# A change to a kernel

A Trainium2 kernel in Tile for eight cores. Each change is traced through the code before it is run; then its result is given, and at the end why.

## The inputs

From the reference program:

~~~python
D_MODEL = 1024
BATCH = 1
SEQ = 512
DEPTH = 2
GRID_W = 64
CTX_LEN = 256
ROPE_THETA = 10000.0
NORM_EPS = 1e-6
NEG_INF = -1e30
BLOCK = 128
WINDOW = 128
A_HEADS = 8
A_KV_HEADS = 2
A_HEAD_DIM = 64
B_HEADS = 4
B_QK_DIM = 64
B_V_DIM = 2 * B_QK_DIM
A_Q_W = A_HEADS * A_HEAD_DIM
A_KV_W = A_KV_HEADS * A_HEAD_DIM
B_QK_W = B_HEADS * 2 * B_QK_DIM
B_V_W = B_HEADS * B_V_DIM
AB_Q_W = A_Q_W + B_QK_W
AB_IN_W = AB_Q_W + 2 * A_KV_W + B_QK_W + B_V_W
AB_OUT_W = A_Q_W + B_V_W
C_HEADS = 16
C_Q_LORA = 384
C_KV_LORA = 256
C_NOPE = 64
C_ROPE = 32
C_V = 64
C_IN_W = C_Q_LORA + C_KV_LORA + C_ROPE
C_OUT_W = C_HEADS * C_V
FFN_HIDDEN = ((8 * D_MODEL + 3 * 256 - 1) // (3 * 256)) * 256
N_EVEN = (DEPTH + 1) // 2
N_ODD = DEPTH // 2
F32 = jnp.float32
kernel_name = 'hybrid_dit_swa_diff_mla_prefix'
_drawn_inputs = setup_float32
def setup_float32(seed: int = 0) -> dict:
    key = jax.random.key(0)
    ks = jax.random.split(key, 20)
    def nrm(k, shape, scale):
        return jax.random.normal(k, shape, F32) * scale
    d = D_MODEL
    return {
        'x': nrm(ks[0], (BATCH, SEQ, d), 1.0),
        'c': nrm(ks[1], (BATCH, d), 1.0),
        'ctx': nrm(ks[2], (BATCH, CTX_LEN, d), 1.0),
        'c_ctx': nrm(ks[3], (d,), 1.0),
        'ada_w': nrm(ks[4], (DEPTH, d, 6 * d), 0.5 * d ** -0.5),
        'ada_b': nrm(ks[5], (DEPTH, 6 * d), 0.01),
        'norm_g': 1.0 + nrm(ks[6], (DEPTH, 4, d), 0.05),
        'ffn_w13': nrm(ks[7], (DEPTH, d, 2 * FFN_HIDDEN), d ** -0.5),
        'ffn_w2': nrm(ks[8], (DEPTH, FFN_HIDDEN, d), FFN_HIDDEN ** -0.5),
        'ab_w_in': nrm(ks[9], (N_EVEN, d, AB_IN_W), d ** -0.5),
        'ab_w_out': nrm(ks[10], (N_EVEN, AB_OUT_W, d), AB_OUT_W ** -0.5),
        'ab_sink': nrm(ks[11], (N_EVEN, A_HEADS), 0.5),
        'diff_lambda': nrm(ks[12], (N_EVEN, 4, B_QK_DIM), 0.1),
        'diff_subln_g': 1.0 + nrm(ks[13], (N_EVEN, B_V_DIM), 0.05),
        'mla_w_in': nrm(ks[14], (N_ODD, d, C_IN_W), d ** -0.5),
        'mla_q_norm_g': 1.0 + nrm(ks[15], (N_ODD, C_Q_LORA), 0.05),
        'mla_kv_norm_g': 1.0 + nrm(ks[16], (N_ODD, C_KV_LORA), 0.05),
        'mla_wq_b': nrm(ks[17], (N_ODD, C_Q_LORA, C_HEADS * (C_NOPE + C_ROPE)), C_Q_LORA ** -0.5),
        'mla_wkv_b': nrm(ks[18], (N_ODD, C_KV_LORA, C_HEADS * (C_NOPE + C_V)), C_KV_LORA ** -0.5),
        'mla_w_out': nrm(ks[19], (N_ODD, C_OUT_W, d), C_OUT_W ** -0.5),
    }
def setup_float32(seed=0):
    import zlib
    import numpy as np
    out = dict(_drawn_inputs(seed))
    spreads = {}
    factors = {'ab_sink': 55.296,
     'diff_lambda': 3.827,
     'diff_subln_g': 3.257,
     'mla_q_norm_g': 8.0,
     'mla_kv_norm_g': 3.924}
    for name, (base, spread) in spreads.items():
        noise = np.random.default_rng([zlib.crc32(name.encode()), seed]).standard_normal(out[name].shape)
        drawn = base * np.exp(spread * noise) if base else spread * noise
        out[name] = jnp.asarray(drawn.astype(out[name].dtype))
    for name, factor in factors.items():
        out[name] = (out[name] * factor).astype(out[name].dtype)
    return out
def setup_inputs():
    return {k: jnp.asarray(v).astype(jnp.bfloat16) for k, v in setup_float32(0).items()}
~~~

## The kernel

This version passes the check below. Parts that the changes do not touch are left out, as marked.

~~~python
import math
import numpy as np
import ml_dtypes
import concourse.bass as bass
import concourse.tile as tile
from concourse import mybir
ALL = ("core_a", "core_b", "hbm")
BF = mybir.dt.bfloat16
F32 = mybir.dt.float32
ACTF = mybir.ActivationFunctionType
OP = mybir.AluOpType
AX = mybir.AxisListType
G8 = [list(range(8))]
EPS = 1e-6
LAM_INIT0 = 0.8 - 0.6 * math.exp(-0.3 * 0)
def input_shard_spec():
    return {
        "c": (None, ALL),
        "c_ctx": (ALL,),
        "ada_w": (None, ALL, None),
        "ffn_w2": (None, ALL, None),
        "ab_sink": (None, ALL),
        "mla_wq_b": (None, None, ALL),
        "mla_wkv_b": (None, None, ALL),
    }
def _rot(dim):
    half, quarter = dim // 2, dim // 4
    r = np.zeros((dim, dim), np.float32)
    for b in (0, half):
        for i in range(quarter):
            r[b + i, b + quarter + i] = -1.0
            r[b + quarter + i, b + i] = 1.0
    return r
def _tables(dim):
    half, quarter = dim // 2, dim // 4
    inv = (10000.0 ** (-np.arange(0, half, 2, dtype=np.float32) / half)).astype(np.float32)
    n = np.arange(512)
    row, col = (n // 64).astype(np.float32), (n % 64).astype(np.float32)
    ang = np.zeros((dim, 512), np.float32)
    for b, pos in ((0, row), (half, col)):
        a = pos[None, :] * inv[:, None]
        ang[b:b + quarter] = a
        ang[b + quarter:b + half] = a
    return np.cos(ang), np.sin(ang)
# ... lines 45 to 48 left out
    def put(name, arr, row0=0):
        nonlocal off
        full = np.zeros((128, arr.shape[1]), np.float32)
        full[row0:row0 + arr.shape[0]] = arr
        cols[name] = (off, off + arr.shape[1])
        parts.append(full)
        off += arr.shape[1]
# ... lines 56 to 75 left out
def kernel(tc, ins, outs):
# ... lines 77 to 80 left out
    V, S, P, T = nc.vector, nc.scalar, nc.gpsimd, nc.tensor
    from contextlib import ExitStack
    es = ExitStack()
    with es:
# ... lines 85 to 89 left out
        def w1(shape, dtype=F32):
            n_w1[0] += 1
            return psum.tile(shape, dtype, tag="w1", name=f"w1_{n_w1[0]}")
        def acc():
            n_w1[0] += 1
            return pacc.tile([128, 1024], F32, tag="acc", name=f"acc_{n_w1[0]}")
        def sb(shape, name, dtype=BF, tag=None):
            return pool.tile(shape, dtype, name=name, tag=tag or name)
        K = sb([128, cdata.shape[1]], "K")
        nid = ccols["ident"][1]
        n32 = ccols["rot32"][0]
        on1024 = sb([128, 128], "on1024")
        on128 = sb([128, 128], "on128")
        on384 = sb([128, 128], "on384")
        on256 = sb([128, 128], "on256")
        ones = sb([128, 128], "ones")
        epst = sb([128, 1], "epst", F32)
        V.memset(epst[:], EPS)
        V.memset(ones[:], 1.0)
        cvb = sb([128, 2], "cvb")
        ada_sb = sb([128, 2, 6144], "ada_sb")
# ... lines 111 to 114 left out
        ET = mybir.EngineType
# ... lines 116 to 131 left out
        tok = sb([96, 1024], "tok")
        lamv = sb([128, 4, 64], "lamv")
        snk = sb([128, 1], "snk")
        win = ins["ab_w_in"][0].rearrange("(k p) n -> p k n", p=128)
# ... lines 136 to 139 left out
        def gated(gate, dmas):
            for d in dmas:
                tc.add_manual_dep(d.ins, gate.ins.name,
                                  mybir.DependencyInfo(mybir.DependencyClass.Sync, mybir.DependencyReason.DATA),
                                  reason="keep the DMA queues free for the exchange before this load")
# ... lines 145 to 156 left out
        def load_ffn(l):
            a = sb([128, 8, 704], f"w13_{l}", tag="w13")
            src = ins["ffn_w13"][l].rearrange("(k p) n -> p k n", p=128)
            b = sb([128, 3, 1024], f"w2_{l}", tag="w2")
            w13.append(a)
            w2.append(b)
            return [
                nc.sync.dma_start(out=a[:, :, 0:352], in_=src[:, :, bass.ds(pid * 352, 352)]),
                nc.sync.dma_start(out=a[:, :, 352:704], in_=src[:, :, bass.ds(pid * 352 + 2816, 352)]),
                nc.sync.dma_start(out=b[:, 0:2, :], in_=ins["ffn_w2"][l][0:256].rearrange("(k p) n -> p k n", p=128)),
                nc.sync.dma_start(out=b[0:96, 2, :], in_=ins["ffn_w2"][l][256:352])]
        def load_mid(gate):
            gated(gate, [
                nc.sync.dma_start(out=K[:, n32:], in_=cdram[:, n32:]),
                nc.sync.dma_start(out=ada_sb[:, 0, 2048:6144], in_=ins["ada_w"][0][:, 2048:6144]),
                nc.sync.dma_start(out=ada_sb[:, 1, :], in_=ins["ada_w"][1]),
                nc.sync.dma_start(out=wo[:], in_=ins["ab_w_out"][0].rearrange("(k p) n -> p k n", p=128))] + load_ffn(0))
# ... lines 174 to 179 left out
        def load_late(gate):
            gated(gate, [
                nc.sync.dma_start(out=wmi[:], in_=ins["mla_w_in"][0].rearrange("(k p) n -> p k n", p=128)),
                *[nc.sync.dma_start(out=t[:, :, h * w_:(h + 1) * w_],
                                    in_=ins[src][0].rearrange("(k p) n -> p k n", p=128)[:, :, h * st + c0:h * st + c0 + w_])
                  for t, src, st, c0, w_ in ((wqn, "mla_wq_b", 96, 0, 64), (wqr, "mla_wq_b", 96, 64, 32),
                                             (wkn, "mla_wkv_b", 128, 0, 64), (wvn, "mla_wkv_b", 128, 64, 64))
                  for h in range(2)]])
        def fold_gains():
            for t, g0, nk in ((wqn, 64, 3), (wqr, 64, 3), (wkn, 67, 2), (wvn, 67, 2)):
                V.tensor_tensor(t[:], t[:], gT[:, g0:g0 + nk].unsqueeze(2).to_broadcast([128, nk, t.shape[2]]), OP.mult)
        def kc(name, lo=0, hi=128):
            a, b = ccols[name]
            return K[lo:hi, a:b]
        ident = kc("ident")
        def exchange(pairs, **mode):
            with tc.collective(replica_groups=G8, shared_outs=[d for d, _, _ in pairs], sems=len(pairs)) as cc:
                for (d, s, pat), sem in zip(pairs, cc.sems):
                    inc = cc.remote_dma_broadcast_einops(d, s, remote_sem=sem, **{mode["kind"]: pat})
                    cc.wait_inc(sem, inc, acquire=[d])
        cv = sb([128, 2], "cv", F32)
        th = sb([128, 2], "cth", F32)
        cs = sb([128, 2], "cs")
        V.tensor_copy(cv[:], cvb[:])
        S.activation(th[:], cv[:], ACTF.Exp, scale=-1.0)
        V.tensor_scalar(th[:], th[:], 1.0, None, OP.add)
        V.reciprocal(th[:], th[:])
        V.tensor_tensor(cs[:], cv[:], th[:], OP.mult)
        adaT = sb([128, 96, 2], "adaT", F32)
        adab = sb([128, 96], "adab", F32)
        gT = sb([128, 70], "gT", F32)
        def ada_mm(b0, b1, tag):
            n = b1 - b0
            ps = w1([128, n, 2])
            for i in range(n):
                b = b0 + i
                T.matmul(ps[:, i, :], lhsT=ada_sb[:, b // 48, (b % 48) * 128:(b % 48 + 1) * 128], rhs=cs[:],
                         start=True, stop=True)
            mine = sb([128, n * 2], f"adam{tag}", F32)
            cp = V.tensor_copy(mine[:], ps[:].rearrange("p a b -> p (a b)"))
            every = sb([128, 8, n * 2], f"adae{tag}", F32, tag="hx0")
            exchange([(every[:], mine[:], "R p f -> S p R f")], kind="repeat")
            return every, cp
        def ada_sum(every, b0, b1, tag, e0):
            n = b1 - b0
            tmp = sb([128, n * 2], f"adas{tag}", F32)
            V.tensor_reduce(tmp[:], every[:, :, (b0 - e0) * 2:(b1 - e0) * 2].rearrange("p r f -> p f r"), AX.X, OP.add)
            V.tensor_tensor(adaT[:, b0:b1, :], tmp[:].rearrange("p (a b) -> p a b", b=2),
                            adab[:, b0:b1].unsqueeze(2).to_broadcast([128, n, 2]), OP.add)
        CG, XG = (0, 32, 1), (32, 64, 0)
        X = sb([128, 8, 96], "X", F32)
        def own_tokens():
            xp = w1([128, 8, 96], BF)
            for k in range(8):
                T.transpose(xp[:, k, :], tok[:, k * 128:(k + 1) * 128], ident[0:96, 0:96])
            V.tensor_copy(X[:], xp[:])
        def ada(l, i):
            return adaT[:, l * 48 + i * 8:l * 48 + i * 8 + 8, :]
        def gvec(l, i):
            return gT[:, (l * 4 + i) * 8:(l * 4 + i) * 8 + 8].unsqueeze(2).to_broadcast([128, 8, 2])
        def make_mod(l, norm, scale_i, name):
            t = sb([128, 8, 2], name, F32)
            V.scalar_tensor_tensor(t[:], ada(l, scale_i), 1.0, gvec(l, norm), OP.add, OP.mult)
            return t
        def make_gate(l, norm, gate_i, name):
            t = sb([128, 8, 2], name, F32)
            V.tensor_tensor(t[:], ada(l, gate_i), gvec(l, norm), OP.mult)
            return t
        def bc(col2, j, w):
            return col2[:, :, j:j + 1].to_broadcast([128, 8, w])
        cnt = [0]
        def rsqrt(r, ps, eps_n=1.0):
            S.activation(r, ps, ACTF.Ln, bias=epst[:], scale=eps_n)
            S.activation(r, r, ACTF.Exp, scale=-0.5)
        def rb(r, w, n=8):
            return r.unsqueeze(1).to_broadcast([128, n, w])
        wq0 = nc.sync.dma_start(out=wqk[:, :, 0:64], in_=win[:, :, bass.ds(pid * 64, 64)])
        ev_a, cp_a = ada_mm(0, 16, "a")
        load_qkv(cp_a)
        qT = {u: sb([128, 768], f"q{u}") for u in "AB"}
        kT = {u: sb([128, 768], f"k{u}") for u in "AB"}
        vA = sb([128, 6, 128], "vA")
        vB = sb([128, 6, 128], "vB")
        q2 = [sb([128, 512], f"mq{h}") for h in range(2)]
        k2 = [sb([128, 768], f"mk{h}") for h in range(2)]
        gated(cp_a, [
            nc.gpsimd.dma_start(out=snk[:], in_=ins["ab_sink"][0:1, :].to_broadcast([128, 1])),
            nc.gpsimd.dma_start(out=lamv[:], in_=ins["diff_lambda"][0:1].to_broadcast([128, 4, 64])),
            *[P.memset(t[64:128, :], v_) for u in "AB" for t, v_ in ((qT[u], 0.0), (kT[u], 1.0))], P.memset(vA[:], 1.0),
            P.memset(on1024[:], 1.0 / 1024), P.memset(on128[:], 1.0 / 128), P.memset(on384[:], 1.0),
            P.memset(on256[:], 1.0 / 256),
            *[P.memset(t[h][96:128, :], v_) for h in range(2) for t, v_ in ((q2, 0.0), (k2, 1.0))]])
        hx = sb([128, 8, 512], "hx0")
        hc = sb([128, 8, 256], "hc0", tag="hg0")
        ss = sb([128, 6], "ss", F32)
        rr = sb([128, 6], "rr", F32)
        dg = sb([128, 6, 128], "dg")
        def sumsq(n, eng):
            jk = sb([128, 1024], f"jk{n}", tag=f"part{n % 3}")
            if eng is V:
                V.scalar_tensor_tensor(jk[:], xt[:, n, :], 1.0, xt[:, n, :], OP.mult, OP.mult, accum_out=ss[:, n:n + 1])
            else:
                S.activation(jk[:], xt[:, n, :], ACTF.Square, accum_out=ss[:, n:n + 1])
        def diags(lo, hi):
            S.activation(rr[:, lo:hi], ss[:, lo:hi], ACTF.Ln, bias=epst[:], scale=1.0 / 1024)
            S.activation(rr[:, lo:hi], rr[:, lo:hi], ACTF.Exp, scale=-0.5)
            for n in range(lo, hi):
                V.tensor_scalar(dg[:, n, :], ident, rr[:, n:n + 1], None, OP.mult)
        def normed(dst, lo, hi, j, k, eng):
            ps = w1([128, (hi - lo) * 128])
            for n in range(lo, hi):
                T.matmul(ps[:, (n - lo) * 128:(n - lo + 1) * 128], lhsT=xt[:, n, k * 128:(k + 1) * 128],
                         rhs=dg[:, n, :], start=True, stop=True)
            if eng is S:
                return S.activation(dst[:, k, :], ps[:], ACTF.Identity, scale=mod0[:, k, j:j + 1],
                                    bias=adaT[:, k, j:j + 1])
            return V.tensor_scalar(dst[:, k, :], ps[:], mod0[:, k, j:j + 1], adaT[:, k, j:j + 1], OP.mult, OP.add)
        sumsq(0, S)
        sumsq(1, V)
        gp = w1([128, 96], BF)
        T.transpose(gp[:, 0:96], adab_r[:], ident[0:96, 0:96])
        gp2 = w1([128, 96], BF)
        T.transpose(gp2[:, 0:70], g_r[:], ident[0:70, 0:70])
        sumsq(2, S)
        sumsq(3, V)
        diags(0, 4)
        V.tensor_copy(adab[:], gp[:, 0:96])
        V.tensor_copy(gT[:], gp2[:, 0:70])
        ada_sum(ev_a, 0, 16, "a", 0)
        mod0 = make_mod(0, 0, 1, "mod00")
        aq, ak = acc(), acc()
        for i in range(7):
            T.matmul(aq[:, 0:512], lhsT=xt[:, 0, 0:128], rhs=xt[:, 0, 0:512], start=True, stop=True)
        def qk_mm(k, h, lo, hi):
            for a_, c0 in ((aq, 0), (ak, 128)):
                T.matmul(a_[:, lo:hi], lhsT=wqk[:, k, c0:c0 + 128], rhs=h[:, k, :], start=(k == 0), stop=(k == 7))
# ... lines 316 to 327 left out
        for a_, c0 in ((aq, 0), (ak, 128)):
            raw = sb([128, 512], f"raw{c0}", tag="raw" if c0 == 0 else "qr")
            S.copy(raw[:], a_[:, 0:512])
            raws.append(raw)
        last = None
        for k in range(8):
# ... lines 334 to 337 left out
        load_mid(last)
        for k in (5, 6, 7):
            qk_mm(k, hc, 512, 768)
        prs = []
        for raw in raws:
            pr = w1([128, 512])
            T.matmul(pr[:], lhsT=kc("rot64"), rhs=raw[:], start=True, stop=True)
            prs.append(pr)
        rots = []
        for dst, raw, pr, a_, c0 in ((qT, raws[0], prs[0], aq, 0), (kT, raws[1], prs[1], ak, 128)):
            t1 = sb([128, 512], f"rp1{c0}", tag=f"rp1{c0}")
            t2 = sb([128, 512], f"rp2{c0}", tag=f"rp2{c0}")
            P.tensor_tensor(t1[:], raw[:], kc("cos64"), OP.mult)
            V.tensor_tensor(t2[:], pr[:], kc("sin64"), OP.mult)
            V.tensor_tensor(dst["A"][0:64, 0:512], t1[0:64, :], t2[0:64, :], OP.add)
            S.copy(dst["A"][0:64, 512:768], a_[0:64, 512:768])
            S.copy(dst["B"][0:64, 512:768], a_[64:128, 512:768])
            rots.append((dst["B"][0:64, 0:512], t1, t2))
        for d, t1, t2 in rots:
            V.tensor_tensor(d, t1[64:128, :], t2[64:128, :], OP.add)
        for j in range(6):
            pv = w1([128, 192])
            for k in range(8):
                lt = hx[:, k, j * 128:(j + 1) * 128] if j < 4 else hc[:, k, (j - 4) * 128:(j - 3) * 128]
                T.matmul(pv[:], lhsT=lt, rhs=wv[:, k, :], start=(k == 0), stop=(k == 7))
            S.copy(vA[:, j, 0:64], pv[:, 0:64])
            S.copy(vB[:, j, :], pv[:, 64:192])
        snk32 = sb([128, 1], "snk32", F32)
        V.tensor_copy(snk32[:], snk[:])
        nsnk = sb([128, 1], "nsnk", F32)
        V.tensor_scalar(nsnk[:], snk32[:], -8.0, None, OP.mult)
        snkrow = sb([65, 128], "snkrow")
        P.memset(snkrow[:], 0.0)
        P.memset(snkrow[:, 64:128], 1.0)
        lt = sb([128, 2, 64], "lt", F32)
        V.tensor_tensor(lt[:], lamv[:].rearrange("p (a b) d -> p a b d", b=2)[:, :, 0, :],
                        lamv[:].rearrange("p (a b) d -> p a b d", b=2)[:, :, 1, :], OP.mult)
        ls = sb([128, 2], "ls", F32)
        V.tensor_reduce(ls[:], lt[:], AX.X, OP.add)
        le = sb([128, 2], "le", F32)
        S.activation(le[:], ls[:], ACTF.Exp)
        nlam = sb([128, 1], "nlam", F32)
        V.tensor_tensor(nlam[:], le[:, 1:2], le[:, 0:1], OP.subtract)
        V.tensor_scalar(nlam[:], nlam[:], -LAM_INIT0, None, OP.add)
        sg = sb([128, 1], "sg", F32)
        V.tensor_scalar(sg[:], gT[:, 69:70], 1.0 - LAM_INIT0, None, OP.mult)
        def window(n):
            return max(n - 1, 0), min(n + 1, 3)
        nms = {}
        for u in "AB":
            nms[u] = sb([128, 6, 2], f"nm{u}", F32)
            P.memset(nms[u][:], 3.0e38)
        def max_step(u, i):
            q, kk, nm = qT[u], kT[u], nms[u]
            if i < 4:
                n = i
                lo, hi = window(n) if u == "A" else (0, 3)
                wdt = (hi - lo + 1) * 128
                ps = w1([128, 512])
                side = [b for b in range(lo, hi + 1) if b != n] if u == "A" else []
                for x_, b in enumerate(side):
                    T.matmul(ps[:, (b - lo) * 128:(b - lo + 1) * 128], lhsT=ident,
                             rhs=kc("mge") if b < n else kc("mle"), start=(x_ == 0), stop=False,
                             skip_group_check=True)
                T.matmul(ps[:, 0:wdt], lhsT=q[:, n * 128:(n + 1) * 128], rhs=kk[:, lo * 128:(hi + 1) * 128],
                         start=(not side), stop=True, skip_group_check=bool(side))
                V.tensor_reduce(nm[:, n, 0:1], ps[:, 0:wdt], AX.X, OP.max, negate=True)
            else:
                ps = w1([128, 2, 256])
                for j in range(2):
                    n = (i - 4) * 2 + j
                    T.matmul(ps[:, j, :], lhsT=q[:, n * 128:(n + 1) * 128], rhs=kk[:, 512:768],
                             start=True, stop=True)
                V.tensor_reduce(nm[:, (i - 4) * 2:(i - 4) * 2 + 2, 1:2], ps[:], AX.X, OP.max, negate=True)
        def max_min(u):
            nmb = sb([128, 6], f"nmb{u}")
            nm = nms[u]
            if u == "A":
                nmf = sb([128, 6], f"nmf{u}", F32)
                V.tensor_tensor(nmf[:], nm[:, :, 0], nm[:, :, 1], OP.min)
                V.tensor_scalar(nmb[:], nmf[:], nsnk[:], None, OP.min)
            else:
                V.tensor_tensor(nmb[:], nm[:, :, 0], nm[:, :, 1], OP.min)
            return nmb
        def max_rows(u, nmb):
            q = qT[u]
            pr1 = w1([128, 512])
            for n in range(4):
                T.matmul(pr1[64:65, n * 128:(n + 1) * 128], lhsT=nmb[:, n:n + 1], rhs=ident, start=True, stop=True)
            S.copy(q[64:65, 0:512], pr1[64:65, :])
            pr2 = w1([128, 512])
            for n in range(4, 6):
                T.matmul(pr2[64:65, (n - 4) * 128:(n - 3) * 128], lhsT=nmb[:, n:n + 1], rhs=ident, start=True, stop=True)
            S.copy(q[64:65, 512:768], pr2[64:65, 0:256])
        ptn = [0]
        def inv(o, d):
            S.activation(o, d, ACTF.Ln)
            S.activation(o, o, ACTF.Exp, scale=-1.0)
        def expT(ps, w, scale):
            ptn[0] += 1
            pt = sb([128, 512], f"pt{ptn[0]}", tag=f"pt{ptn[0] % 4}")
            S.activation(pt[:, 0:w], ps, ACTF.Exp, scale=scale)
            return pt
        def scores(u, j, part):
            q, kk = qT[u], kT[u]
            ps = w1([128, 512])
            lo, hi = {"x": (0, 4), "c": (4, 6), "w": (window(j)[0], window(j)[1] + 1) if j < 4 else None}[part]
            wdt = (hi - lo) * 128
            side = [b for b in range(lo, hi) if b != j] if part == "w" else []
            for i, b in enumerate(side):
                T.matmul(ps[:, (b - lo) * 128:(b - lo + 1) * 128], lhsT=ident,
                         rhs=kc("mle") if b > j else kc("mge"), start=(i == 0), stop=False, skip_group_check=True)
            T.matmul(ps[:, 0:wdt], lhsT=kk[:, j * 128:(j + 1) * 128], rhs=q[:, lo * 128:hi * 128],
                     start=not side, stop=True, skip_group_check=bool(side))
            return expT(ps[:, 0:wdt], wdt, 0.125), lo * 128, hi * 128
        def out_mm(o, lhsT, p, start, stop):
            pt, lo, hi = p
            T.matmul(o[:, lo:hi], lhsT=lhsT, rhs=pt[:, 0:hi - lo], start=start, stop=stop, skip_group_check=True)
        def spread(at, o, rec, lo, hi):
            V.tensor_tensor(at[lo:hi, :, 32:96], o[lo:hi, 0:512].rearrange("p (s f) -> p s f", s=8),
                            rec[lo:hi, 0:512].rearrange("p (s f) -> p s f", s=8), OP.mult)
            V.tensor_tensor(at[lo:hi, :, 0:32], o[lo:hi, 512:768].rearrange("p (s f) -> p s f", s=8),
                            rec[lo:hi, 512:768].rearrange("p (s f) -> p s f", s=8), OP.mult)
        for i in range(7):
            max_step("A", i)
        nmbA = max_min("A")
        max_step("B", 0)
        max_step("B", 1)
        max_rows("A", nmbA)
        stA = [(4, "x"), (4, "c"), (5, "c"), (0, "w"), (1, "w"), (2, "w"), (3, "w"), (5, "x")]
        oA = acc()
        psk = sb([65, 768], "psk")
        prev = []
        for i, (j, part) in enumerate(stA):
            p = scores("A", j, part)
            if i < 5:
                max_step("B", i + 2)
            if i == 3:
                S.activation(psk[64:65, :], qT["A"][64:65, :], ACTF.Exp, scale=0.125, bias=snk32[64:65, :])
            if i == 4:
                nmbB = max_min("B")
            if i == 5:
                max_rows("B", nmbB)
                T.matmul(oA[:, 0:512], lhsT=snkrow[64:65, :], rhs=psk[64:65, 0:512], start=False, stop=False,
                         skip_group_check=True)
                T.matmul(oA[:, 512:768], lhsT=snkrow[64:65, :], rhs=psk[64:65, 512:768], start=False, stop=True,
                         skip_group_check=True)
            prev.append((i, j, p))
            if len(prev) > 1:
                i_, j_, p_ = prev.pop(0)
                out_mm(oA, vA[:, j_, :], p_, i_ in (0, 1), False)
        pB = [scores("B", 4, "c"), scores("B", 5, "c")]
        i_, j_, p_ = prev.pop(0)
        out_mm(oA, vA[:, j_, :], p_, False, True)
        atA = sb([64, 8, 96], "atA")
        recA = sb([64, 768], "recA", F32)
        numA = sb([64, 768], "numA", F32, tag="psk2")
        S.activation(recA[:], oA[64:128, 0:768], ACTF.Ln)
        V.tensor_copy(numA[:], oA[0:64, 0:768])
        oB = acc()
        out_mm(oB, vB[:, 4, :], pB[0], True, False)
        out_mm(oB, vB[:, 5, :], pB[1], False, True)
        dB = acc()
        stB = [(0, "x"), (1, "x"), (2, "x"), (3, "x"), (4, "x"), (5, "x")]
        prev = []
        for i, (j, part) in enumerate(stB):
            p = scores("B", j, part)
            if i == 1:
                S.activation(recA[:], recA[:], ACTF.Exp, scale=-1.0)
                spread(atA, numA, recA, 0, 64)
                rA = sb([64, 8, 96], "rA")
                exchange([(rA[:], atA[:], "R p S f -> S p R f")], kind="rearrange")
                out_mm(dB, ones[:], pB[0], True, False)
                out_mm(dB, ones[:], pB[1], False, True)
            prev.append((i, j, p))
            if len(prev) > 1:
                i_, j_, p_ = prev.pop(0)
                out_mm(oB, vB[:, j_, :], p_, i_ == 0, False)
                out_mm(dB, ones[:], p_, i_ == 0, False)
        recB = sb([128, 768], "recB", F32)
        inv(recB[:, 512:768], dB[:, 512:768])
        i_, j_, p_ = prev.pop(0)
        out_mm(dB, ones[:], p_, False, True)
        out_mm(oB, vB[:, j_, :], p_, False, True)
        atB = sb([128, 8, 96], "atB")
        inv(recB[:, 0:512], dB[:, 0:512])
        V.tensor_tensor(atB[:, :, 0:32], oB[:, 512:768].rearrange("p (s f) -> p s f", s=8),
                        recB[:, 512:768].rearrange("p (s f) -> p s f", s=8), OP.mult)
        V.tensor_tensor(atB[:, :, 32:96], oB[:, 0:512].rearrange("p (s f) -> p s f", s=8),
                        recB[:, 0:512].rearrange("p (s f) -> p s f", s=8), OP.mult)
        rB = sb([128, 8, 96], "rB")
        exchange([(rB[:], atB[:], "R p S f -> S p R f")], kind="rearrange")
        ev_b, _ = ada_mm(16, 96, "b")
        own_tokens()
        rA2 = sb([128, 4, 96], "rA2")
        rAv = rA[:].rearrange("p (a b) f -> p a b f", b=2)
        S.copy(rA2[0:64], rAv[:, :, 0, :])
        V.tensor_copy(rA2[64:128], rAv[:, :, 1, :])
        def warm(n):
            ps = w1([128, 512])
            for _ in range(n):
                T.matmul(ps[:], lhsT=ident, rhs=K[:, 0:512], start=True, stop=True)
        MT = [(0, 128), (128, 128), (256, 96)]
        def ffn_bias(l, cls):
            shf = sb([128, 8, 2], f"shf{l}", tag="shf")
            V.tensor_copy(shf[:], ada(l, 3))
            bt = sb([128, 2, 3], f"fb{l}", F32, tag="fb")
            yield bt
            ps = w1([128, 2, 3])
            for g in range(2):
                for mi, (m0, ms) in enumerate(MT):
                    for k in range(8):
                        T.matmul(ps[0:ms, g, mi:mi + 1], lhsT=w13[l][:, k, g * 352 + m0:g * 352 + m0 + ms],
                                 rhs=shf[:, k, cls:cls + 1], start=(k == 0), stop=(k == 7))
                yield
            V.tensor_copy(bt[:, :, 0:2], ps[:, :, 0:2])
            V.tensor_copy(bt[0:96, :, 2:3], ps[0:96, :, 2:3])
            yield
        y0 = acc()[:].rearrange("p (m f) -> p m f", m=8)
        def out_proj(hs, src):
            for m in range(8):
                for h in hs:
                    T.matmul(y0[:, m, 0:96], lhsT=wo[:, h, m * 128:(m + 1) * 128], rhs=src[:, h % 4, :],
                             start=(h == 0 and m % 4 == 0), stop=(h == 7), skip_group_check=True)
        out_proj(range(4), rA2)
        dO = sb([128, 4, 96], "dO", F32)
        dsq = sb([128, 4, 96], "dsq")
        drs = sb([128, 4, 96], "drs", F32, tag="psk2")
        dn = sb([128, 4, 96], "dn")
        rBv = rB[:].rearrange("p (h m) f -> p h m f", m=2)
        V.scalar_tensor_tensor(dO[:], rBv[:, :, 1, :], nlam[:], rBv[:, :, 0, :], OP.mult, OP.add)
        S.activation(dsq[:], dO[:], ACTF.Square)
        ps = w1([128, 4, 96])
        T.matmul(ps[:], lhsT=on128[:], rhs=dsq[:], start=True, stop=True)
        ada_sum(ev_b, 16, 40, "b", 16)
        bias0 = ffn_bias(0, 1)
        bt0 = next(bias0)
        warm(4)
        S.activation(drs[:], ps[:], ACTF.Ln, bias=epst[:])
        S.activation(drs[:], drs[:], ACTF.Exp, scale=-0.5)
        V.scalar_tensor_tensor(dn[:], dO[:], sg[:], drs[:], OP.mult, OP.mult)
        out_proj(range(4, 8), dn)
        gate01 = make_gate(0, 1, 2, "gate01")
        mod02 = make_mod(0, 2, 4, "mod02")
        v2 = sb([128, 6, 2, 128], "v2", tag="hx0")
        step_gate = [None]
        def load_ffn1(gate):
            gated(gate, [nc.sync.dma_start(out=wmo[:], in_=ins["mla_w_out"][0].rearrange("(k p) n -> p k n", p=128))]
                  + load_ffn(1))
        FG = [(0, 32, 1), (32, 32, 0), (64, 32, 0)]
        swap = [False]
        def lnexp_set():
            S.preload_act_table_set("natural_log_exp_and_others")
        def rsq(r, ps, scale=1.0):
            if swap[0]:
                lnexp_set()
            S.activation(r, ps, ACTF.Ln, bias=epst[:], scale=scale)
            S.activation(r, r, ACTF.Exp, scale=-0.5)
        def post(name, gi, ys, gate, stat, mod=None, shift=None, h=None):
            t0, w, j = FG[gi]
# ... lines 598 to 601 left out
            for y, k0 in ys():
                n = y.shape[1]
                S.activation(sq[:, k0:k0 + n, :], y, ACTF.Square)
                step_gate[0] = V.tensor_tensor(t[:, k0:k0 + n, :], y, gate[:, k0:k0 + n, j:j + 1].to_broadcast([128, n, w]),
                                               OP.mult)
# ... lines 607 to 612 left out
            if mod is None:
                V.tensor_tensor(h, x, t[:], OP.add)
                yield
                return
            V.tensor_tensor(x, x, t[:], OP.add)
            yield
            sq2 = sb([128, 8, 32], f"sr{name}", tag=f"sqg{gi}")
            u = h if shift is None else sb([128, 8, 32], f"u{name}", F32, tag=f"tg{gi}")[:]
            S.activation(sq2[:], x, ACTF.Square)
            V.tensor_tensor(u, x, bc(mod, j, w), OP.mult)
            yield
# ... lines 624 to 629 left out
            V.tensor_tensor(u, u, rb(r[:, 1, :], w), OP.mult)
            V.tensor_tensor(h, u, bc(shift, j, w), OP.add)
            yield
        def step(*gens):
            live = False
            for g in gens:
                try:
                    next(g)
                    live = True
                except StopIteration:
                    pass
            return live
        evn = [0]
        hid, part, rcs = {}, {}, {}
        def gather_g(l, gi, src):
            h = sb([128, 8, 8, 32], f"hg{l}{gi}", tag=f"hg{gi}")
            exchange([(h[:], src, "R p k f -> S p R k f")], kind="repeat")
            return h
        def ffn_chain(name, gi, ys, gate, stat, mod, u, r2):
            yield from post(name, gi, ys, gate, stat, mod, None, u)
            yield
            rsq(r2, stat[1])
            yield
        def gather_u(l, gi, u, r2):
            h = sb([128, 8, 8, 32], f"hg{l}{gi}", tag=f"hg{gi}")
            rg = sb([128, 8, 32], f"rg{l}{gi}", F32, tag="rgat")
            exchange([(h[:], u, "R p k f -> S p R k f"), (rg[:], r2, "R p f -> S p R f")], kind="repeat")
            return h, rg
        def ffn_in(l, gi, h, mi, rg=None, bt=None):
            wa = w13[l]
            if mi == 0:
                hid[gi] = sb([128, 3, 256], f"hid{l}{gi}", tag=f"hid{gi % 2}")
            m0, ms = MT[mi]
            pg = w1([128, 2, 8, 32])
            evn[0] += 1
            tt = sb([128, 256], f"tt{evn[0]}", F32, tag=f"tt{evn[0] % 2}")
            ga, up = (pg[0:ms, g].rearrange("p a b -> p (a b)") for g in range(2))
            first = None
            for g in range(2):
                for k in range(8):
                    i = T.matmul(pg[0:ms, g], lhsT=wa[:, k, g * 352 + m0:g * 352 + m0 + ms], rhs=h[:, :, k, :],
                                 start=(k == 0), stop=(k == 7))
                    first = first or i
                if g == 0:
                    yield first
            if rg is None:
                S.activation(tt[0:ms], ga, ACTF.Silu)
                V.tensor_tensor(hid[gi][0:ms, mi, :], tt[0:ms], up, OP.mult)
                yield first
                return
            ta, tu = (sb([128, 256], f"t{c}{evn[0]}", F32, tag=f"t{c}{mi}") for c in "au")
            rr = rg[0:ms].rearrange("p a b -> p (a b)")
            V.tensor_tensor(ta[0:ms], ga, rr, OP.mult)
            V.tensor_tensor(tu[0:ms], up, rr, OP.mult)
            yield first
            S.activation(ta[0:ms], ta[0:ms], ACTF.Silu, bias=bt[0:ms, 0, mi:mi + 1])
            V.scalar_tensor_tensor(hid[gi][0:ms, mi, :], tu[0:ms], bt[0:ms, 1, mi:mi + 1], ta[0:ms], OP.add, OP.mult)
            yield first
        def ffn_out(l, gi):
            wb = w2[l]
            pt_ = part[gi] = sb([128, 8, 8, 32], f"part{l}{gi}", tag=f"part{gi}")
            for mp in range(4):
                py = w1([128, 2, 8, 32])
                for mm in range(2):
                    m = mp * 2 + mm
                    for mi, (m0, ms) in enumerate(MT):
                        T.matmul(py[:, mm].rearrange("p a b -> p (a b)"), lhsT=wb[0:ms, mi, m * 128:(m + 1) * 128],
                                 rhs=hid[gi][0:ms, mi, :], start=(mi == 0), stop=(mi == 2))
                dst = pt_[:, :, 2 * mp:2 * mp + 2, :].rearrange("p s m f -> p m s f")
                if mp % 2:
                    S.copy(dst, py[:])
                else:
                    V.tensor_copy(dst, py[:])
# ... lines 703 to 708 left out
        def fold(gi, y):
            rc = rcs[gi]
            for r in range(8):
                T.matmul(y.rearrange("p a b -> p (a b)"), lhsT=ident,
                         rhs=rc[:, r].rearrange("p m f -> p (m f)"), start=(r == 0), stop=(r == 7))
            return [(y, 0)]
        dmy = sb([1, 2], "dmy", F32)
        def touch(func, src):
            S.activation(dmy[0:1, 0:1], src, func)
        def run(gen, *between):
            last = None
            for v in gen:
                last = v
                step(*between)
            return last
        def enter_ffn(l, first, rest, hs, bias, bt):
            r2f = sb([128, 32], f"r2f{l}", F32, tag="r2f")
            chain0 = first(r2f[:])
            step(chain0)
            warm(2)
            step(chain0)
            step(bias)
            warm(2)
            step(chain0)
            step(chain0)
            warm(1)
            step(chain0, *rest)
            step(bias)
# ... lines 737 to 739 left out
            step(*rest)
            warm(2)
            step(*rest)
            step(*rest)
# ... lines 744 to 749 left out
            hg = {g: gather_g(l, g, t) for g, t in hs[1:]}
            touch(ACTF.Silu, hs[-1][1][0:1, 7, 31:32])
            step(f[1])
            step(f[1])
            step(f[0])
            step(f[2])
            step(f[2])
            step(f[1])
            step(f[2])
            return hg
        h2 = [sb([128, 8, 32], f"h2{g}", tag=f"h{g}")[:] for g in range(3)]
        cps = acc()
        hgs = enter_ffn(
            0, lambda r2: ffn_chain("a0", 0, lambda: [(y0[:, :, 0:32], 0)], gate01, (cps[:, 0:32], cps[:, 32:64]), mod02, h2[0], r2),
            [post(f"a{g}", g, (lambda t0=FG[g][0]: [(y0[:, :, t0:t0 + 32], 0)]), gate01,
                  (cps[:, g * 64:g * 64 + 32], cps[:, g * 64 + 32:g * 64 + 64]), mod02, ada(0, 3), h2[g]) for g in (1, 2)],
            list(enumerate(h2)), bias0, bt0)
        run(ffn_in(0, 1, hgs[1], 0))
        ada_sum(ev_b, 40, 96, "c", 16)
        gate03 = make_gate(0, 3, 5, "gate03")
        mod10 = make_mod(1, 0, 1, "mod10")
        sh = sb([128, 8, 2], "shb")
        V.tensor_copy(sh[:], ada(1, 0))
        gate11 = make_gate(1, 1, 2, "gate11")
        mod12 = make_mod(1, 2, 4, "mod12")
        gate13 = make_gate(1, 3, 5, "gate13")
        V.memset(v2[:, :, :, 64:128], 1.0)
        run(ffn_out(0, 0))
        run(ffn_in(0, 1, hgs[1], 1))
        load_late(run(ffn_in(0, 1, hgs[1], 2)))
        latA = sb([128, 5, 2, 8, 32], "latA", tag="wqk")
        latC = sb([128, 2, 8, 32], "latC")
        krE = sb([32, 3, 8, 32], "krE")
        bW = sb([128, 6, 2], "bW", F32)
        def shift_latents():
            ps = w1([128, 6, 2])
            for m in range(6):
                n = 128 if m < 5 else 32
                for k in range(8):
                    T.matmul(ps[0:n, m, :], lhsT=wmi[:, k, m * 128:m * 128 + n], rhs=sh[:, k, :], start=(k == 0), stop=(k == 7))
            V.tensor_copy(bW[:, 0:5, :], ps[:, 0:5, :])
            V.tensor_copy(bW[0:32, 5, :], ps[0:32, 5, :])
        def scale_shift(gi, pl, pk, st2, sq, krs):
            w, cls = FG[gi][1:]
            r2 = sb([128, 32], f"r2{gi}", F32)
            lt = sb([128, 5, 32], f"lt{gi}", F32, tag=f"tg{gi}")
            rsq(r2[:], st2)
            V.tensor_tensor(lt[:], pl, rb(r2[:], w, 5), OP.mult)
            V.tensor_tensor(lt[:], lt[:], bW[:, 0:5, cls:cls + 1].to_broadcast([128, 5, w]), OP.add)
            S.activation(sq[:], lt[:], ACTF.Square)
            krt = sb([32, 32], f"krt{gi}", F32)
            V.tensor_tensor(krt[:], pk, r2[0:32, :], OP.mult)
            V.tensor_scalar(krs[:], krt[:], bW[0:32, 5, cls:cls + 1], None, OP.add)
            return lt
        def latents(gi, u, ps, st2):
            t0, w, cls = FG[gi]
# ... lines 806 to 816 left out
            if st2 is None:
                lt = pl
                S.activation(sq[:, m0:5, :], pl[:, m0:5, :], ACTF.Square)
                V.tensor_copy(krs[:], pk)
            else:
                lt = scale_shift(gi, pl, pk, st2, sq, krs)
            yield
            st = ps[:, 192:256].rearrange("p (a f) -> p a f", a=2)
# ... lines 825 to 833 left out
            if gi:
                rsq(r[:, 0, :], st[:, 0, :], 1.0 / 384)
            V.tensor_tensor(lat[:, 3:5, :], lt[:, 3:5, :], rb(r[:, 1, :], w, 2), OP.mult)
            if gi:
                V.tensor_tensor(lat[:, 0:3, :], lt[:, 0:3, :], rb(r[:, 0, :], w, 3), OP.mult)
            yield
            dst = latA[:, :, gi - 1, :, :] if gi else latC[:]
# ... lines 841 to 845 left out
        def tail0(gi):
            ps = acc() if gi == 2 else shared
            o = 256 if gi == 1 else 0
            yf = ps[:, o:o + 256].rearrange("p (m f) -> p m f", m=8)
            ps = ps[:, 512 + o:768 + o]
            yield from post(f"b{gi}", gi, lambda: fold(gi, yf), gate03, (ps[:, 0:32], ps[:, 224:256]), mod10,
                            None if gi else ada(1, 0), h3[gi][:])
            yield from latents(gi, h3[gi], ps, ps[:, 224:256] if gi else None)
# ... lines 854 to 890 left out
        SC = 96 ** -0.5
        KC = {0: 256, 1: 0, 2: 512}
        QC = {1: 0, 2: 256}
        def rope32(src, n, g, dsts, name):
            pr = w1([128, 512])
            T.matmul(pr[0:n, 0:256], lhsT=K[0:n, ccols["rot32"][0]:ccols["rot32"][0] + n], rhs=src, start=True, stop=True)
            t1 = sb([64, 256], f"rr1{name}", tag=f"rr1{name[0]}")
            t2 = sb([64, 256], f"rr2{name}", tag=f"rr2{name[0]}")
            c0, s0 = (ccols[x_][0] + QC[g] for x_ in ("cos32", "sin32"))
            P.tensor_tensor(t1[0:n, :], src, K[0:n, c0:c0 + 256], OP.mult)
# ... lines 901 to 905 left out
        def lat_of(g, k):
            return latA[:, 3 + k, g - 1, :, :] if g else latC[:, k, :, :]
# ... lines 908 to 914 left out
                qr = sb([64, 256], f"qr{g}", tag="qr")
# ... lines 916 to 950 left out
        def mmax_early(h):
            for n in range(2):
                ps = w1([128, 512])
                T.matmul(ps[:], lhsT=q2[h][:, n * 128:(n + 1) * 128], rhs=k2[h][:, 0:512], start=True, stop=True)
                V.tensor_reduce(nm2[h][:, n, 0:1], ps[:], AX.X, OP.max, negate=True)
                yield
# ... lines 957 to 967 left out
        def chain(*gens):
            for g in gens:
                yield from g
# ... lines 971 to 993 left out
        def mrow(h):
            nmb = sb([128, 4], f"mnmb{h}")
            V.tensor_tensor(nmb[:], nm2[h][:, :, 0], nm2[h][:, :, 1], OP.min)
            pr1 = w1([128, 512])
            for n in range(4):
                T.matmul(pr1[96:97, n * 128:(n + 1) * 128], lhsT=nmb[:, n:n + 1], rhs=ident, start=True, stop=True,
                         tile_position=(0, 96))
            S.copy(q2[h][96:97, :], pr1[96:97, :])
        om = {}
        def mexp(h, j):
            ps = w1([128, 512])
            T.matmul(ps[:], lhsT=k2[h][:, j * 128:(j + 1) * 128], rhs=q2[h][:], start=True, stop=True)
            return expT(ps[:], 512, SC)
        def mpv(h, j, pt):
            if j == 0:
                om[h] = acc()
            T.matmul(om[h][:, 0:512], lhsT=v2[:, j, h, :], rhs=pt[:], start=(j == 0), stop=(j == 5))
        at2 = sb([128, 8, 64], "at2", tag="atB")
        def mfin(h):
            rec = sb([64, 512], f"mrec{h}", F32, tag="recA" if h == 0 else "psk2")
            if h == 0:
                V.reciprocal(rec[:], om[h][64:128, 0:512])
            else:
                inv(rec[:], om[h][64:128, 0:512])
            V.tensor_tensor(at2[h * 64:(h + 1) * 64].rearrange("p s (g f) -> p g s f", g=2),
                            om[h][0:64, 0:512].rearrange("p (g s f) -> p g s f", g=2, s=8),
                            rec[:].rearrange("p (g s f) -> p g s f", g=2, s=8), OP.mult)
# ... lines 1021 to 1032 left out
        prev = None
# ... lines 1034 to 1044 left out
        prev = p
# ... lines 1046 to 1109 left out
~~~

## The check

Each version is built for the chip and then run in the instruction-level simulator with its race detector on. The run must end, and the outputs must be finite and agree with the reference within bounds. A version can fail by a data race, a semaphore race, a deadlock, NaN or inf, wrong values, a read of memory that it has not written, or a refusal by the build. The simulator fills memory that was never written with NaN and refuses most reads of bytes that still belong to an earlier tile. Tile gives a tile its slot at its first write; tiles of one tag take their slots in the order in which the code first writes them, while other ready work may be reordered; a deadlock over slots is found when the kernel is built.

## Change 1, to the kernel above

~~~diff
--- before.py
+++ after.py
@@ -208,7 +208,7 @@
         adaT = sb([128, 96, 2], "adaT", F32)
         adab = sb([128, 96], "adab", F32)
         gT = sb([128, 70], "gT", F32)
-        def ada_mm(b0, b1, tag):
+        def ada_mm(b0, b1, tag, etag="hx0"):
             n = b1 - b0
             ps = w1([128, n, 2])
             for i in range(n):
@@ -217,7 +217,7 @@
                          start=True, stop=True)
             mine = sb([128, n * 2], f"adam{tag}", F32)
             cp = V.tensor_copy(mine[:], ps[:].rearrange("p a b -> p (a b)"))
-            every = sb([128, 8, n * 2], f"adae{tag}", F32, tag="hx0")
+            every = sb([128, 8, n * 2], f"adae{tag}", F32, tag=etag)
             exchange([(every[:], mine[:], "R p f -> S p R f")], kind="repeat")
             return every, cp
         def ada_sum(every, b0, b1, tag, e0):
@@ -353,15 +353,19 @@
             S.copy(dst["A"][0:64, 512:768], a_[0:64, 512:768])
             S.copy(dst["B"][0:64, 512:768], a_[64:128, 512:768])
             rots.append((dst["B"][0:64, 0:512], t1, t2))
-        for d, t1, t2 in rots:
-            V.tensor_tensor(d, t1[64:128, :], t2[64:128, :], OP.add)
-        for j in range(6):
+        def warm(n):
+            ps = w1([128, 512])
+            for _ in range(n):
+                T.matmul(ps[:], lhsT=ident, rhs=K[:, 0:512], start=True, stop=True)
+        def v_mm(j):
             pv = w1([128, 192])
             for k in range(8):
                 lt = hx[:, k, j * 128:(j + 1) * 128] if j < 4 else hc[:, k, (j - 4) * 128:(j - 3) * 128]
                 T.matmul(pv[:], lhsT=lt, rhs=wv[:, k, :], start=(k == 0), stop=(k == 7))
             S.copy(vA[:, j, 0:64], pv[:, 0:64])
             S.copy(vB[:, j, :], pv[:, 64:192])
+        for j in range(2):
+            v_mm(j)
         snk32 = sb([128, 1], "snk32", F32)
         V.tensor_copy(snk32[:], snk[:])
         nsnk = sb([128, 1], "nsnk", F32)
@@ -369,18 +373,6 @@
         snkrow = sb([65, 128], "snkrow")
         P.memset(snkrow[:], 0.0)
         P.memset(snkrow[:, 64:128], 1.0)
-        lt = sb([128, 2, 64], "lt", F32)
-        V.tensor_tensor(lt[:], lamv[:].rearrange("p (a b) d -> p a b d", b=2)[:, :, 0, :],
-                        lamv[:].rearrange("p (a b) d -> p a b d", b=2)[:, :, 1, :], OP.mult)
-        ls = sb([128, 2], "ls", F32)
-        V.tensor_reduce(ls[:], lt[:], AX.X, OP.add)
-        le = sb([128, 2], "le", F32)
-        S.activation(le[:], ls[:], ACTF.Exp)
-        nlam = sb([128, 1], "nlam", F32)
-        V.tensor_tensor(nlam[:], le[:, 1:2], le[:, 0:1], OP.subtract)
-        V.tensor_scalar(nlam[:], nlam[:], -LAM_INIT0, None, OP.add)
-        sg = sb([128, 1], "sg", F32)
-        V.tensor_scalar(sg[:], gT[:, 69:70], 1.0 - LAM_INIT0, None, OP.mult)
         def window(n):
             return max(n - 1, 0), min(n + 1, 3)
         nms = {}
@@ -458,14 +450,27 @@
                             rec[lo:hi, 0:512].rearrange("p (s f) -> p s f", s=8), OP.mult)
             V.tensor_tensor(at[lo:hi, :, 0:32], o[lo:hi, 512:768].rearrange("p (s f) -> p s f", s=8),
                             rec[lo:hi, 512:768].rearrange("p (s f) -> p s f", s=8), OP.mult)
-        for i in range(7):
-            max_step("A", i)
+        max_step("A", 4)
+        max_step("A", 5)
+        v_mm(2)
+        max_step("A", 0)
+        max_step("A", 1)
+        v_mm(3)
+        max_step("A", 2)
+        max_step("A", 3)
+        v_mm(4)
+        max_step("A", 6)
+        v_mm(5)
         nmbA = max_min("A")
+        for d, t1, t2 in rots:
+            V.tensor_tensor(d, t1[64:128, :], t2[64:128, :], OP.add)
+        max_rows("A", nmbA)
         max_step("B", 0)
         max_step("B", 1)
-        max_rows("A", nmbA)
         stA = [(4, "x"), (4, "c"), (5, "c"), (0, "w"), (1, "w"), (2, "w"), (3, "w"), (5, "x")]
         oA = acc()
+        lt = sb([128, 2, 64], "lt", F32)
+        ls = sb([128, 2], "ls", F32)
         psk = sb([65, 768], "psk")
         prev = []
         for i, (j, part) in enumerate(stA):
@@ -476,8 +481,10 @@
                 S.activation(psk[64:65, :], qT["A"][64:65, :], ACTF.Exp, scale=0.125, bias=snk32[64:65, :])
             if i == 4:
                 nmbB = max_min("B")
+                V.tensor_tensor(lt[:], lamv[:].rearrange("p (a b) d -> p a b d", b=2)[:, :, 0, :],
+                                lamv[:].rearrange("p (a b) d -> p a b d", b=2)[:, :, 1, :], OP.mult)
+                V.tensor_reduce(ls[:], lt[:], AX.X, OP.add)
             if i == 5:
-                max_rows("B", nmbB)
                 T.matmul(oA[:, 0:512], lhsT=snkrow[64:65, :], rhs=psk[64:65, 0:512], start=False, stop=False,
                          skip_group_check=True)
                 T.matmul(oA[:, 512:768], lhsT=snkrow[64:65, :], rhs=psk[64:65, 512:768], start=False, stop=True,
@@ -486,57 +493,70 @@
             if len(prev) > 1:
                 i_, j_, p_ = prev.pop(0)
                 out_mm(oA, vA[:, j_, :], p_, i_ in (0, 1), False)
+        i_, j_, p_ = prev.pop(0)
+        max_rows("B", nmbB)
+        out_mm(oA, vA[:, j_, :], p_, False, True)
+        own_tokens()
         pB = [scores("B", 4, "c"), scores("B", 5, "c")]
-        i_, j_, p_ = prev.pop(0)
-        out_mm(oA, vA[:, j_, :], p_, False, True)
         atA = sb([64, 8, 96], "atA")
         recA = sb([64, 768], "recA", F32)
-        numA = sb([64, 768], "numA", F32, tag="psk2")
         S.activation(recA[:], oA[64:128, 0:768], ACTF.Ln)
-        V.tensor_copy(numA[:], oA[0:64, 0:768])
         oB = acc()
         out_mm(oB, vB[:, 4, :], pB[0], True, False)
         out_mm(oB, vB[:, 5, :], pB[1], False, True)
+        pairB = sb([128, 256], "pairB", tag="rp10")
+        V.tensor_tensor(pairB[:], pB[0][0][:, 0:256], pB[1][0][:, 0:256], OP.add)
         dB = acc()
-        stB = [(0, "x"), (1, "x"), (2, "x"), (3, "x"), (4, "x"), (5, "x")]
-        prev = []
-        for i, (j, part) in enumerate(stB):
-            p = scores("B", j, part)
-            if i == 1:
+        rA = sb([64, 8, 96], "rA")
+        pB2 = []
+        pairs = {}
+        for j in range(6):
+            p = scores("B", j, "x")
+            if j:
+                out_mm(oB, vB[:, j - 1, :], pB2[-1], j == 1, False)
+            if j in (1, 3):
+                pairs[j] = sb([128, 512], f"pair{j}", tag="raw" if j == 1 else "qr")
+                V.tensor_tensor(pairs[j][:], pB2[-1][0][:], p[0][:], OP.add)
+            pB2.append(p)
+            if j == 1:
                 S.activation(recA[:], recA[:], ACTF.Exp, scale=-1.0)
-                spread(atA, numA, recA, 0, 64)
-                rA = sb([64, 8, 96], "rA")
+                spread(atA, oA, recA, 0, 64)
                 exchange([(rA[:], atA[:], "R p S f -> S p R f")], kind="rearrange")
-                out_mm(dB, ones[:], pB[0], True, False)
-                out_mm(dB, ones[:], pB[1], False, True)
-            prev.append((i, j, p))
-            if len(prev) > 1:
-                i_, j_, p_ = prev.pop(0)
-                out_mm(oB, vB[:, j_, :], p_, i_ == 0, False)
-                out_mm(dB, ones[:], p_, i_ == 0, False)
+            if j == 3:
+                out_mm(dB, ones[:], (pairB, 512, 768), True, True)
+                out_mm(dB, ones[:], (pairs[1], 0, 512), True, False)
+            if j == 4:
+                out_mm(dB, ones[:], (pairs[3], 0, 512), False, False)
+            if j == 5:
+                out_mm(dB, ones[:], pB2[4], False, False)
+        prev = [(5, 5, pB2[5])]
         recB = sb([128, 768], "recB", F32)
         inv(recB[:, 512:768], dB[:, 512:768])
         i_, j_, p_ = prev.pop(0)
         out_mm(dB, ones[:], p_, False, True)
         out_mm(oB, vB[:, j_, :], p_, False, True)
         atB = sb([128, 8, 96], "atB")
-        inv(recB[:, 0:512], dB[:, 0:512])
+        rA2 = sb([128, 4, 96], "rA2")
+        rAv = rA[:].rearrange("p (a b) f -> p a b f", b=2)
+        for b_ in range(2):
+            V.tensor_copy(rA2[b_ * 64:(b_ + 1) * 64], rAv[:, :, b_, :])
+        S.activation(recB[:, 0:512], dB[:, 0:512], ACTF.Ln)
+        for c in range(2):
+            S.activation(recB[:, c * 256:(c + 1) * 256], recB[:, c * 256:(c + 1) * 256], ACTF.Exp, scale=-1.0)
         V.tensor_tensor(atB[:, :, 0:32], oB[:, 512:768].rearrange("p (s f) -> p s f", s=8),
                         recB[:, 512:768].rearrange("p (s f) -> p s f", s=8), OP.mult)
-        V.tensor_tensor(atB[:, :, 32:96], oB[:, 0:512].rearrange("p (s f) -> p s f", s=8),
-                        recB[:, 0:512].rearrange("p (s f) -> p s f", s=8), OP.mult)
+        for c in range(2):
+            V.tensor_tensor(atB[:, c * 4:c * 4 + 4, 32:96], oB[:, c * 256:(c + 1) * 256].rearrange("p (s f) -> p s f", s=4),
+                            recB[:, c * 256:(c + 1) * 256].rearrange("p (s f) -> p s f", s=4), OP.mult)
         rB = sb([128, 8, 96], "rB")
         exchange([(rB[:], atB[:], "R p S f -> S p R f")], kind="rearrange")
-        ev_b, _ = ada_mm(16, 96, "b")
-        own_tokens()
-        rA2 = sb([128, 4, 96], "rA2")
-        rAv = rA[:].rearrange("p (a b) f -> p a b f", b=2)
-        S.copy(rA2[0:64], rAv[:, :, 0, :])
-        V.tensor_copy(rA2[64:128], rAv[:, :, 1, :])
-        def warm(n):
-            ps = w1([128, 512])
-            for _ in range(n):
-                T.matmul(ps[:], lhsT=ident, rhs=K[:, 0:512], start=True, stop=True)
+        le = sb([128, 2], "le", F32)
+        S.activation(le[:], ls[:], ACTF.Exp)
+        nlam = sb([128, 1], "nlam", F32)
+        V.tensor_tensor(nlam[:], le[:, 1:2], le[:, 0:1], OP.subtract)
+        V.tensor_scalar(nlam[:], nlam[:], -LAM_INIT0, None, OP.add)
+        sg = sb([128, 1], "sg", F32)
+        V.tensor_scalar(sg[:], gT[:, 69:70], 1.0 - LAM_INIT0, None, OP.mult)
         MT = [(0, 128), (128, 128), (256, 96)]
         def ffn_bias(l, cls):
             shf = sb([128, 8, 2], f"shf{l}", tag="shf")
@@ -559,6 +579,8 @@
                 for h in hs:
                     T.matmul(y0[:, m, 0:96], lhsT=wo[:, h, m * 128:(m + 1) * 128], rhs=src[:, h % 4, :],
                              start=(h == 0 and m % 4 == 0), stop=(h == 7), skip_group_check=True)
+        ev_b, _ = ada_mm(16, 40, "b")
+        ev_c, _ = ada_mm(40, 96, "c", "part0")
         out_proj(range(4), rA2)
         dO = sb([128, 4, 96], "dO", F32)
         dsq = sb([128, 4, 96], "dsq")
@@ -765,7 +787,7 @@
                   (cps[:, g * 64:g * 64 + 32], cps[:, g * 64 + 32:g * 64 + 64]), mod02, ada(0, 3), h2[g]) for g in (1, 2)],
             list(enumerate(h2)), bias0, bt0)
         run(ffn_in(0, 1, hgs[1], 0))
-        ada_sum(ev_b, 40, 96, "c", 16)
+        ada_sum(ev_c, 40, 96, "c", 40)
         gate03 = make_gate(0, 3, 5, "gate03")
         mod10 = make_mod(1, 0, 1, "mod10")
         sh = sb([128, 8, 2], "shb")
~~~

### Trace

1. Hunks in order.
 - `ada_mm` gains `etag`; `every` takes that tag.
 - The `rots` adds move later. `warm` moves up. The V projection becomes `v_mm(j)`, with 0 and 1 at once and 2 to 5 later (PSUM tag w1).
 - The lambda block is taken out.
 - A's max steps run 4,5,0,1,2,3,6 with `v_mm` between; `max_rows("A")` now precedes B's steps.
 - `lt`, `ls` are made before the A loop and filled at `i == 4`; `max_rows("B")` moves after the loop, as does `own_tokens()`.
 - `numA` (psk2) goes; `pairB` (rp10) and `pairs` (raw, qr) come; the dB sums are regrouped; `spread` reads `oA`.
 - `rA2` copies go to V; recB and atB are split in halves; `le`, `nlam`, `sg` follow the rB exchange.
 - The ada exchange splits into b (16 to 40, hx0) and c (40 to 96, part0); the later sum reads `ev_c`.

2. Do the split ada indices match? `ada_mm(16, 40, "b")` makes n=24, so `every` is [128,8,48]. `ada_sum(ev_b, 16, 40, "b", 16)` reads columns 0:48. For c, n=56, `every` is [128,8,112], and `ada_sum(ev_c, 40, 96, "c", 40)` reads 0:112. The block columns run from b=16 (l 0, column 2048) to b=95 (l 1, column 6016:6144); the head of `load_mid` fills `ada_sb[:, 0, 2048:6144]` and `ada_sb[:, 1, :]`. Users before the c sum are `ada(0,2)`, `ada(0,4)`, `ada(0,3)`, i.e. blocks 16 to 39, all from b. `ada(0,5)` begins at 40 and is used by `gate03` after c's sum. The indices agree.

3. Can part0 hold `ev_c`? Size is 8·112·4 = 3584 bytes, under the 4096 of `part{l}{gi}` ([128,8,8,32] bf16). Earlier tiles of the tag are `jk0` and `jk3`, write-only scratch of `sumsq`. The next printed one is `part[0]` in `run(ffn_out(0, 0))`, coded after `ada_sum(ev_c, ...)`. So `part00` waits on a reader that stands before it. Some lines of enter_ffn are left out; the printed `ffn_out(0, 0)` call comes after it. Peers write this tile remotely, but `shared_outs` names it, and the collective has ready signals for its peers. No cycle shows.

4. hx0: ev_a, hx, ev_b, v2. hx is last read in `v_mm(3)`, long before ada_mm b. v2's printed first write is `V.memset(v2[:, :, :, 64:128], 1.0)`, after ev_b's only reader. All cores issue rA, rB, b, c in one order. The slot order is free of a loop.

5. Is every A maximum ready? Steps 4 and 5 fill nm[:,0:4,1:2], steps 0 to 3 fill [:,0:4,0:1], step 6 fills [:,4:6,1:2]; [:,4:6,0] holds 3.0e38 from the memset. `max_min("A")` follows all seven. Do the A steps need the moved adds? Those adds write `dst["B"][0:64, 0:512]`, while A's half is still written in the first loop. B's steps are coded after the adds. Hence no unwritten half of qT["B"] or kT["B"] is read.

6. B's row 64. `max_step("B", 0)` and `1` precede the loop; i=0..4 give steps 2 to 6, and `max_min("B")` at i=4 stands after step 6. `max_rows("B", nmbB)` then writes row 64, before `scores("B", 4, "c")`. During the max steps row 64 is the memset zero. The order closes it.

7. Does vA arrive in time? `v_mm(0)` to `v_mm(5)` all stand before `oA = acc()`. In `v_mm`, `lt` is local, so it does not touch the later tile `lt`. Each pv has its own S readers directly after, so w1 slots turn over.

8. The oA group: i=1 pops item 0 (start, columns 0:512), i=2 pops item 1 (start, 512:768), which is the other 2 KiB bank. The sink products at i=5 add with start False. After the loop the sole remaining item is (7,5), stop True. One item is left because seven were popped, so `pop(0)` is sound.

9. pt slots, four tags. With pB at tags a,b: p0 takes c, p1 d, p2 a, p3 b, p4 c, p5 d. a and b are last read by the two oB products and the pairB add, all before the loop. p0 is read by oB at j=1 and the pair add at j=1, before p4. p1 is read at j=1 and by oB at j=2, before p5. There is no wait on a later instruction.

10. The dB sums. Columns 512:768 get pairB = keys 4 and 5 for context queries, start and stop True. At j=1 `pB2[-1]` is p0, so pair1 = p0+p1; at j=3 `pB2[-1]` is p2, so pair3 = p2+p3. j=3 starts 0:512 with pair1, j=4 adds pair3, j=5 adds `pB2[4]`, and the tail adds p5 with stop. Every key appears once. The two starts lie in different banks, so the Trainium skill's statement that `first_mm` clears bits over the 2 KiB bank costs neither sum. The pairs round to bf16; each relative error is at most about 2^-8, small for a softmax denominator.

11. Reused tags. rp10 held t1 of q, last read by the moved rots add, before pairB. raw and qr held the raw tiles, read by the rot64 products and the P multiplies before `v_mm`. The later `qr{g}` follows pair3's reader. Each pairing is the same size or smaller.

12. Does removing numA leave dB stuck? If acc had two slots, dB needs oA free. Its readers are the Ln and `spread(atA, oA, recA, 0, 64)` at j=1; dB's first write is at j=3. spread needs only the recA Exp and atA. No dB product is needed for those, so the wait ends. The multiply takes oA as its only PSUM input, which the Trainium skill's PSUM page allows VectorE; it writes SBUF.

13. The tail. V copies rA into rA2 before the atB multiplies, so V may wait for peers; each peer's atA comes from its own earlier spread, and that closes the cycle question. The Ln of recB[:,0:512] follows dB's stop product. For c=0,1, `oB[:, c*256:...]` as s=4, f=64 lands in `atB[:, c*4:c*4+4, 32:96]`, width 64: eight blocks, all filled.

14. Lambda: `lt`, `ls` at i=4, `le`, `nlam`, `sg` before `dO` and `dn` read them. `own_tokens` reads tok and ident and fills X; its load is in unseen lines, and Tile orders a read behind its write. Space: adam b and c sum to 192+448 = 640, as the old 160·4; psk2 shrinks by losing numA. No growth.

15. Weighing: no step leads to a fault. The riskiest new access is the remote write of `ev_c` into part0; it is closed by `ada_sum(ev_c, 40, 96, "c", 40)` standing before `run(ffn_out(0, 0))`, with `shared_outs` covering the sender side. Second is oA's longer life, closed by spread at j=1 before dB at j=3. The forecast is a pass, with remaining doubt in unseen lines.

Verdict before the run: it passes the check (chance of passing: 85 in 100).

### Result

The version passed the check.

## Why change 1 passed

A near version deadlocked:

~~~text
concourse.bass_interp.DeadlockException: Deadlock detected!
Tile pt13_673 (needed by I-674, InstActivation from kernel.py::431) is waiting for a slot of tag 'pt1' of pool 'sb' (bufs=1); all of that tag's slots are held by pt9_638.
If the tiles on a line above must be live at the same time, raise bufs= for their tag or give some of them another tag.
Core 0, ins I-679, InstActivation from kernel.py::431 deadlocked waiting for instruction I-674, InstActivation from kernel.py::431 to start in instruction I-679
Core 0, ins I-680, InstMatmult from kernel.py::447 deadlocked waiting for instruction I-674, InstActivation from kernel.py::431 to complete in instruction I-680
[cut]
~~~

From that version to this one:

~~~diff
--- before.py
+++ after.py
@@ -486,7 +486,4 @@
                 V.tensor_reduce(ls[:], lt[:], AX.X, OP.add)
             if i == 5:
-                warm(4)
-                max_rows("B", nmbB)
-                own_tokens()
                 T.matmul(oA[:, 0:512], lhsT=snkrow[64:65, :], rhs=psk[64:65, 0:512], start=False, stop=False,
                          skip_group_check=True)
@@ -497,7 +494,9 @@
                 i_, j_, p_ = prev.pop(0)
                 out_mm(oA, vA[:, j_, :], p_, i_ in (0, 1), False)
+        i_, j_, p_ = prev.pop(0)
+        max_rows("B", nmbB)
+        out_mm(oA, vA[:, j_, :], p_, False, True)
+        own_tokens()
         pB = [scores("B", 4, "c"), scores("B", 5, "c")]
-        i_, j_, p_ = prev.pop(0)
-        out_mm(oA, vA[:, j_, :], p_, False, True)
         atA = sb([64, 8, 96], "atA")
         recA = sb([64, 768], "recA", F32)
@@ -506,4 +505,6 @@
         out_mm(oB, vB[:, 4, :], pB[0], True, False)
         out_mm(oB, vB[:, 5, :], pB[1], False, True)
+        pairB = sb([128, 256], "pairB", tag="rp10")
+        V.tensor_tensor(pairB[:], pB[0][0][:, 0:256], pB[1][0][:, 0:256], OP.add)
         dB = acc()
         rA = sb([64, 8, 96], "rA")
@@ -523,6 +524,5 @@
                 exchange([(rA[:], atA[:], "R p S f -> S p R f")], kind="rearrange")
             if j == 3:
-                out_mm(dB, ones[:], pB[0], True, False)
-                out_mm(dB, ones[:], pB[1], False, True)
+                out_mm(dB, ones[:], (pairB, 512, 768), True, True)
                 out_mm(dB, ones[:], (pairs[1], 0, 512), True, False)
             if j == 4:
~~~

The place most easily broken is the slot of `pt9`, the first context tile of unit B. `expT` tags by `ptn[0] % 4`. The A loop uses `pt1` to `pt8`, `pB` is `pt9` and `pt10`, and the j loop makes `pt11` to `pt16`. So `pt13`, made at j = 2, needs the slot of `pt9`.

In the near version the last reader of `pt9`, `out_mm(dB, ones[:], pB[0], True, False)`, stood at `j == 3`. Ahead of it in TensorE's order stood that trip's `out_mm(oB, vB[:, j - 1, :], pB2[-1], j == 1, False)`, which reads `pt13`. That product waited for `pt13`, `pt13` for the slot, and the slot for a product queued behind. The message shows it: I-674 lacks the slot held by `pt9_638`, and matmul I-680 waits for I-674. I-680 is likely that oB product, since the message gives only its kind and line.

Here `V.tensor_tensor(pairB[:], pB[0][0][:, 0:256], pB[1][0][:, 0:256], OP.add)` and the two oB products read both tiles before the loop, and dB reads `pairB` instead. The kernel before the change read `pB` into dB at `i == 1`, ahead of `pt13`. That the tag has one slot, still held by `pt9`, comes from the message (`bufs=1`); that a tile keeps its slot until all its readers are done is Tile's release rule, which the message does not state; that the two products keep their written order on TensorE comes from `tc.manual_schedule`, in the lines left out.

On a chip. No chip run of this version is shown, and a pass in the simulator leaves that open.

The trace in hindsight. The forecast was right. Step 9 decided it: "a and b are last read by the two oB products and the pairB add, all before the loop", and the slots recount as a = `pt9` and `pt13`, b = `pt10` and `pt14`. Step 12 rested on a guess, "If acc had two slots", because the pool's line is left out; step 3 leaned on left-out lines of `enter_ffn`, and step 14 on the unseen load of `tok`. The pass settles those doubts in the simulator: no cycle over `acc`, over `part0` or over `hx0` arose. Step 15 ranked the `ev_c` tile as the riskiest access; the near run shows that the `pt` slots were a closer danger.

To carry over. When a change delays a read of a tile whose tag has one slot, find the next tile of that tag and check that the delayed read is not queued, on its in-order engine, behind a consumer of that next tile.
